# A change to a kernel

A Trainium2 kernel in raw Bass. Each change is traced through the code before it is run; then its result is given, and at the end why.

## The inputs

From the reference program:

~~~python
D_MODEL = 1024
BATCH = 1
SEQ = 1024
DEPTH = 1
DEC_BATCH = 8
DEC_SEQ = 16
PAST_LEN = 512
CHUNK = 64
H_M = 4
DH_M = 256
W_M = H_M * DH_M
H_F = 16
DH_F = 64
W_F = H_F * DH_F
Q_BLOCK = 128
D_PLE = 256
PEER_HEADS = 8
PEER_KEYS = 128
PEER_N = PEER_KEYS * PEER_KEYS
PEER_DQ = 256
PEER_TOPK = 16
PEER_BLOCK = 128
EPS = 1e-6
_IN_SIZES = (W_M, W_M, W_M, W_M, H_M, H_M, W_F, W_F, W_F, H_F, D_MODEL, D_MODEL)
IN_COLS = sum(_IN_SIZES)
kernel_name = 'hybrid_mlstm_fox_peer_stream_step'
_drawn_inputs = setup_inputs
def setup_inputs(seed: int = 0) -> dict:
    key = jax.random.key(seed)
    ks = jax.random.split(key, 32)
    nrm = lambda i, shape, s: jax.random.normal(ks[i], shape, jnp.float32) * s
    D = D_MODEL
    return {
        'x_prompt': nrm(0, (BATCH, SEQ, D), 1.0),
        'x_sample': nrm(1, (DEC_BATCH, DEC_SEQ, D), 1.0),
        'p_prompt': nrm(2, (DEPTH, BATCH, SEQ, D_PLE), 1.0),
        'p_sample': nrm(3, (DEPTH, DEC_BATCH, DEC_SEQ, D_PLE), 1.0),
        'cache_fox_k': nrm(4, (DEPTH, DEC_BATCH, PAST_LEN, H_F, DH_F), 1.0),
        'cache_fox_v': nrm(5, (DEPTH, DEC_BATCH, PAST_LEN, H_F, DH_F), 1.0),
        'cache_fox_logf': jax.nn.log_sigmoid(3.0 + nrm(6, (DEPTH, DEC_BATCH, PAST_LEN, H_F), 0.5)),
        'state_mlstm_C': nrm(7, (DEPTH, DEC_BATCH, H_M, DH_M, DH_M), 0.1),
        'state_mlstm_n': nrm(8, (DEPTH, DEC_BATCH, H_M, DH_M), 0.1),
        'state_mlstm_m': nrm(9, (DEPTH, DEC_BATCH, H_M), 1.0),
        'norm_mix': 1.0 + nrm(10, (DEPTH, D), 0.02),
        'w_in': nrm(11, (DEPTH, D, IN_COLS), D ** -0.5),
        'mlstm_b_i': nrm(12, (DEPTH, H_M), 0.1),
        'mlstm_b_f': 3.0 + nrm(13, (DEPTH, H_M), 0.5),
        'fox_b_f': 3.0 + nrm(14, (DEPTH, H_F), 0.5),
        'w_br_m': nrm(15, (DEPTH, W_M, D), W_M ** -0.5),
        'w_br_f': nrm(16, (DEPTH, W_F, D), W_F ** -0.5),
        'w_out': nrm(17, (DEPTH, D, D), D ** -0.5),
        'norm_ffn': 1.0 + nrm(18, (DEPTH, D), 0.02),
        'peer_w_q': nrm(19, (DEPTH, D, PEER_HEADS * PEER_DQ), D ** -0.5),
        'peer_keys1': nrm(20, (DEPTH, PEER_HEADS, PEER_KEYS, PEER_DQ // 2), (PEER_DQ // 2) ** -0.5),
        'peer_keys2': nrm(21, (DEPTH, PEER_HEADS, PEER_KEYS, PEER_DQ // 2), (PEER_DQ // 2) ** -0.5),
        'peer_u': nrm(22, (DEPTH, PEER_N, D), D ** -0.5),
        'peer_v': nrm(23, (DEPTH, PEER_N, D), PEER_HEADS ** -0.5),
        'norm_ple': 1.0 + nrm(24, (DEPTH, D), 0.02),
        'w_ple_gate': nrm(25, (DEPTH, D, D), D ** -0.5),
        'w_ple_proj': nrm(26, (DEPTH, D_PLE, D), D_PLE ** -0.5),
        'norm_final': 1.0 + nrm(27, (D,), 0.02),
    }
def setup_inputs(seed=0):
    import zlib
    import numpy as np
    out = dict(_drawn_inputs(seed))
    spreads = {}
    factors = {'cache_fox_logf': 4.277, 'norm_ffn': 2.698, 'norm_ple': 48.406, 'norm_final': 9.698}
    for name, (base, spread) in spreads.items():
        noise = np.random.default_rng([zlib.crc32(name.encode()), seed]).standard_normal(out[name].shape)
        drawn = base * np.exp(spread * noise) if base else spread * noise
        out[name] = __import__('jax').numpy.asarray(drawn.astype(out[name].dtype))
    for name, factor in factors.items():
        out[name] = (out[name] * factor).astype(out[name].dtype)
    return out
~~~

## The kernel

This version passes the check below. Parts that the changes do not touch are left out, as marked.

~~~python
from contextlib import ExitStack
import concourse.bass as bass
from concourse import mybir
F32 = mybir.dt.float32
U32 = mybir.dt.uint32
ALU = mybir.AluOpType
ACT = mybir.ActivationFunctionType
AX = mybir.AxisListType
P = 128
D = 1024
KD = D // P
SEQ, NSEQ, DSEQ, PAST = 1024, 8, 16, 512
# ... lines 13 to 16 left out
H_F, DF = 16, 64
# ... lines 18 to 36 left out
class Stage:
# ... lines 38 to 49 left out
    def sb(self, name, shape, dt=F32):
        return self.ctx.enter_context(self.nc.sbuf_tensor(f"{self.tag}_{name}", shape, dt))
    def ps(self, name, shape):
        return self.ctx.enter_context(self.nc.psum_tensor(f"{self.tag}_psum_{name}", shape, F32))
# ... lines 54 to 56 left out
    def pool_sem(self, name):
        return self.ctx.enter_context(self.nc.semaphore(f"{self.tag}_{name}"))
    def sems(self, names):
        return [self.sem(n) for n in names.split()]
# ... lines 61 to 65 left out
class Constants:
    def __init__(self, K, st):
        self.K = K
        self.filled, self.ident_cut, self.shaped, self.cut, self.reduced = st.sems(
            "filled ident_cut shaped cut reduced")
    def pool(self, pool):
        K = self.K
        pool.memset(K["ident"][:], 0.0).then_inc(self.filled, 1)
# ... lines 74 to 80 left out
        blocks = lambda t: t[:].rearrange("p (n j) -> p n j", n=NSEQ)
# ... lines 82 to 113 left out
class Norm:
    XB = 4
    def __init__(self, K, st, x, g_cols, nt, dest):
        self.K, self.x, self.g_cols, self.nt, self.dest = K, x, g_cols, nt, dest
# ... lines 118 to 120 left out
        self.half = [st.ps(f"half{h}", [P, 512]) for h in range(2)]
        self.gain_in, self.squared, self.meaned, self.rooted, self.inverted, self.normed, self.turned, self.stored = (
            st.sems("gain_in squared meaned rooted inverted normed turned stored"))
# ... lines 124 to 178 left out
def stage_front(nc, K, x, g_cols, aT, aT_later, w_in, z):
    with Stage(nc, "proj0") as st:
        U, nt = 3, FIRST
        STEPS = CHUNKS * nt
# ... lines 183 to 188 left out
        summed, read = st.sems("summed read")
# ... lines 190 to 238 left out
        def _(act):
# ... lines 240 to 242 left out
            for j in range(STEPS):
# ... lines 244 to 246 left out
                act.copy(zs[:, j % SLOTS, :], acc[j % SLOTS][:, 0:CW]).then_inc(read, 1)
# ... lines 248 to 266 left out
def stage_project(nc, K, aT, w_in, z, t0, nt, ex, g0, g1, sc, late):
    with Stage(nc, f"proj{t0}") as st:
        U = 3
        STEPS = CHUNKS * nt
# ... lines 271 to 279 left out
        summed, read = st.sems("summed read")
# ... lines 281 to 284 left out
        block = st.ctx.enter_context(nc.Block())
# ... lines 286 to 319 left out
        def _(act):
            for j in range(STEPS):
# ... lines 322 to 324 left out
                act.copy(zs[:, j % SLOTS, :], acc[j % SLOTS][:, 0:CW]).then_inc(read, 1)
# ... lines 326 to 340 left out
def eye_times(dve, K, out, cols, heads):
    return dve.tensor_tensor(out, K["ident"][:].unsqueeze(1).to_broadcast([P, heads, P]), bc(cols, [P, heads, P]),
                             ALU.mult)
class FoxPrompt:
    def __init__(self, nc, K, st, z, T, b0, b1):
        self.K, self.T, self.b0, self.b1 = K, T, b0, b1
        NB = self.NB = b1 - b0
        self.STEPS = H_F * NB
        self.W = b1 * P
        self.SBUFS = 2 if self.W <= 512 else 1
        self.zr = z[P:TOK, :].rearrange("(t p) n -> p t n", p=P)
        self.q, self.k, self.v = (st.sb(n, [P, 2, w, P]) for n, w in (("fq", NB), ("fk", b1), ("fv", b1)))
        self.qT, self.kT = st.sb("fqT", [DF + 1, 2, NB * P]), st.sb("fkT", [DF + 1, 2, b1 * P])
# ... lines 354 to 363 stand in the diff
        self.groups += [(self.k, self.kT, c, min(4, b1 - c), 1.0) for c in range(0, b1, 4)]
        assert len(self.groups) <= NB
        order = [("head", 0, g) for g in range(len(self.groups))]
        for s in range(self.STEPS + 1):
            order += [("head", hd, g) for hd, g in self.heads_at(s)]
            if s >= 1:
                order += [("prob", s - 1, r) for r in range(self.rounds(s - 1))]
        self.use = {key: n for n, key in enumerate(order)}
# ... lines 372 to 377 left out
    def heads_at(self, s):
        hd, g = s // self.NB + 1, s % self.NB
        return [(hd, g)] if hd < H_F and g < len(self.groups) else []
    def blocks(self, s):
        return self.b0 + s % self.NB + 1
    def rounds(self, s):
        return (self.blocks(s) + 3) // 4
    def score_bank(self, s):
        at = s % self.SBUFS * 512
        return self.s_ps[:, at:at + self.blocks(s) * P]
# ... lines 388 to 393 left out
    def sp_v(self, sp, i):
        if i >= 2:
            sp.wait_ge(self.mixed, (2 * i - 2) * self.NB)
        c = C_VF + i * P
        sp.dma_start(self.v[:, i % 2], self.zr[:, 0:self.b1, c:c + P]).then_inc(self.v_in[i % 2], 16)
    def sp_ck(self, sp, hd):
        if hd >= 2:
            sp.wait_ge(self.scored, (hd - 1) * self.NB)
        sp.dma_start(self.kT[DF:DF + 1, hd % 2, :], self.T["nck"][hd:hd + 1, 0:self.W]).then_inc(self.ck_in[hd % 2], 16)
    def sp_y(self, sp, i):
        sp.wait_ge(self.y_ready, (2 * i + 2) * self.NB)
# ... lines 405 to 414 left out
    def sp_step(self, sp, s):
        hd, b = divmod(s, self.NB)
        if b == 0 and 1 <= hd and hd + 1 < H_F:
            self.sp_ck(sp, hd + 1)
        if b == 1 and hd % 2 == 0 and hd >= 2 and hd < H_F:
            self.sp_y(sp, hd // 2 - 1)
            if hd // 2 + 1 < H_F // 2:
                self.sp_v(sp, hd // 2 + 1)
        if b == self.NB - 1 and hd % 2 == 0 and hd // 2 + 2 < H_F // 2:
            self.sp_qk(sp, hd // 2 + 2)
    def sp_last(self, sp):
        self.sp_y(sp, H_F // 2 - 1)
        for s in range(2):
            sp.wait_ge(self.y_out[s], H_F // 4 * 16)
    def pe_head(self, pe, hd, g):
# ... lines 430 to 432 left out
            pe.wait_ge(self.qk_in[i % 2], (i // 2 + 1) * 32)
        b = self.claim(pe, "head", hd, g)
        for c in range(n):
            mm = pe.transpose(b[0:DF, c * P:(c + 1) * P], src[:, i % 2, c0 + c, e * DF:(e + 1) * DF],
                              self.K["ident"][:])
        mm.then_inc(self.t_full, 1)
# ... lines 439 to 445 stand in the diff
        if s >= self.SBUFS:
            pe.wait_ge(self.expd, s - self.SBUFS + 1)
        out, n = self.score_bank(s), self.blocks(s) * P
        for c in range(0, n, 512):
            w = min(512, n - c)
            pe.matmul(out[:, c:c + w], self.qT[:, hd % 2, b * P:(b + 1) * P], self.kT[:, hd % 2, c:c + w],
                      start=True, stop=(c + w != n))
        pe.matmul(out[:, n - P:n], self.K["ident"][:], self.K["mask"][:], start=False, stop=True).then_inc(self.scored, 1)
    def pe_turn(self, pe, s, r):
        pe.wait_ge(self.expd, s + 1)
        b = self.claim(pe, "prob", s, r)
        for c in range(4 * r, min(4 * r + 4, self.blocks(s))):
            mm = pe.transpose(b[:, (c - 4 * r) * P:(c - 4 * r + 1) * P], self.prob[:, s % 2, c * P:(c + 1) * P],
                              self.K["ident"][:])
        mm.then_inc(self.t_full, 1)
    def pe_mix(self, pe, s, r):
        hd = s // self.NB
        i, e = divmod(hd, 2)
        n = self.blocks(s)
# ... lines 465 to 478 stand in the diff
        if s >= 2:
            dve.wait_ge(self.expd, s - 1)
        dve.tensor_reduce(self.nmax[:, s % 2:s % 2 + 1], self.score_bank(s), AX.X, ALU.max, negate=True
                          ).then_inc(self.maxed, 1)
    def dve_y(self, dve, s):
        hd, b = divmod(s, self.NB)
        i, e = divmod(hd, 2)
# ... lines 486 to 495 stand in the diff
        act.wait_ge(self.t_full, self.use["head", hd, g] + 1)
        if hd >= 2:
            act.wait_ge(self.scored, (hd - 1) * self.NB)
        act.mul(dst[0:DF, hd % 2, c0 * P:(c0 + n) * P], self.turns("head", hd, g)[0:DF, 0:n * P], scale).then_inc(self.t_free, 1)
    def act_exp(self, act, s):
        act.wait_ge(self.maxed, s + 1)
# ... lines 502 to 504 left out
        act.activation(self.prob[:, s % 2, 0:self.blocks(s) * P], self.score_bank(s), ACT.Exp,
                       bias=self.nmax[:, s % 2:s % 2 + 1], accum_out=self.total[:, s % 2:s % 2 + 1]).then_inc(self.expd, 1)
    def act_probs(self, act, s, r):
        n = min(4, self.blocks(s) - 4 * r)
        act.wait_ge(self.t_full, self.use["prob", s, r] + 1)
        if s >= 1:
            act.wait_ge(self.mixed, s)
        act.copy(self.probT[:, 4 * r * P:(4 * r + n) * P], self.turns("prob", s, r)[:, 0:n * P]).then_inc(self.t_free, 1)
class MlstmPrompt:
# ... lines 514 to 517 left out
    def __init__(self, nc, K, st, z, gates, C, m, T, c0, c1):
        H, DA = H_M, DM + 1
        self.nc, self.K, self.z, self.gates, self.C, self.m, self.T, self.c0, self.c1 = nc, K, z, gates, C, m, T, c0, c1
# ... lines 521 to 528 left out
        self.den, self.inv = st.sb("mden", [P, 1]), st.sb("minv", [P, 1])
        self.bank = [st.ps(f"m{n}", [P, 512]) for n in range(self.BANKS)]
        self.full = [st.sem(f"m_full{n}") for n in range(self.BANKS)]
        self.free = [st.sem(f"m_free{n}") for n in range(self.BANKS)]
        (self.set_up, self.q_in, self.k_in, self.v_in, self.o_in, self.gates_in, self.x_set, self.dx_set, self.chain,
         self.m_set, self.e1_set, self.dm_set, self.last_set, self.e2_set, self.w1_set, self.w2_set, self.wd_set,
         self.mixed, self.inter_set, self.kw_set, self.c_set, self.y_head, self.o_set, self.y_out, self.outs) = st.sems(
# ... lines 536 to 539 left out
    def group(self, c, name, h=0):
        at = {"sum": 0, "q0": 1, "q1": 2, "k0": 3, "k1": 4, "rows": 5, "last": 6, "rows_m": 7, "s": 8,
# ... lines 542 to 553 left out
    def rows(self, c):
        t = self.c0 + 1 + c
        return slice(t * P, (t + 1) * P)
# ... lines 557 to 590 left out
    def pe_slot(self, pe, c, k):
        K, H, DA = self.K, H_M, DM + 1
        if k == 1:
# ... lines 594 to 596 left out
            pe.matmul(b[:, 0:H], K["tri"][:], self.g8[:, H:2 * H], start=True, stop=True
                      ).then_inc(self.full[n % self.BANKS], 1)
        if k in (2, 3):
            src, come = ((self.q, self.q_in), (self.k, self.k_in))[k - 2]
            pe.wait_ge(come, c * 16 + 16)
            for j in range(2):
                n = self.group(c, ("q0", "q1", "k0", "k1")[2 * (k - 2) + j])
                b = self.claim(pe, n)
                for i in range(4):
                    mm = pe.transpose(b[:, i * P:(i + 1) * P], src[:, (4 * j + i) * P:(4 * j + i + 1) * P], K["ident"][:])
                mm.then_inc(self.full[n % self.BANKS], 1)
        if k in (4, 6):
            if k == 6:
                n = self.group(c, "last")
                b = self.claim(pe, n)
                pe.wait_ge(self.m_set, c + 1)
                pe.matmul(b[:, 0:2 * H], K["last"][:], self.Mm[:], start=True, stop=True
                          ).then_inc(self.full[n % self.BANKS], 1)
            name, ready, ones, d, mask = (("rows", self.dx_set, "ones", self.dx, "mask") if k == 4 else
                                          ("rows_m", self.dm_set, "negones", self.dM, "maskT"))
# ... lines 617 to 619 left out
            pe.matmul(b[:], K[ones][:], d[:].rearrange("p h t -> p (h t)"), start=True, stop=False)
            for h in range(H):
                mm = pe.matmul(b[:, h * P:(h + 1) * P], K["ident"][:], K[mask][:], start=False, stop=(h == H - 1))
# ... lines 623 to 633 left out
        if k >= 10 and k < 26 and k % 4 == 2:
            h = (k - 10) // 4
            if h == 0:
                pe.wait_ge(self.mixed, c + 1)
# ... lines 638 to 681 left out
    def dve_slot(self, dve, c, k):
        K, H, DA = self.K, H_M, DM + 1
# ... lines 684 to 699 left out
        if k == 5:
# ... lines 701 to 705 left out
            if c >= 1:
                self.wait_full(dve, self.group(c - 1, "last"))
# ... lines 708 to 710 left out
            dve.tensor_tensor(self.Mm[:, H:2 * H], self.b[:], self.Mm[:, 0:H], ALU.add).then_inc(self.m_set, 1)
# ... lines 712 to 727 left out
        if k == 9:
# ... lines 729 to 733 left out
            dve.tensor_tensor(self.A[:].rearrange("p h t -> p (h t)"), self.at(n)[:],
                              self.wD[:].rearrange("p h t -> p (h t)"), ALU.mult).then_inc(self.mixed, 1)
            dve.wait_ge(self.mixed, c + 1)
            dve.sem_inc(self.free[n % self.BANKS], 1)
            self.dve_kw(dve, c, 0)
        if k >= 11 and k < 26 and k % 4 == 3:
# ... lines 740 to 743 left out
            dve.tensor_tensor(self.num[:], self.at(n)[:, 0:DA], self.inter[:], ALU.add).then_inc(self.free[n % self.BANKS], 1)
# ... lines 745 to 759 left out
        if k >= 13 and k < 26 and k % 4 == 1:
            h = (k - 13) // 4
            for j in range(2):
                n = self.group(c, ("c0", "c1")[j], h)
                self.wait_full(dve, n)
                dve.scalar_tensor_tensor(out=self.C[:, 2 * h + j, :], in0=self.C[:, 2 * h + j, :], scalar=self.w2[:, h:h + 1],
                                         in1=self.at(n)[:, 0:DA], op0=ALU.mult, op1=ALU.add).then_inc(self.c_set, 1)
# ... lines 767 to 769 left out
    def act_slot(self, act, c, k):
# ... lines 771 to 785 left out
        if k == 7:
            n = self.group(c, "rows_m")
            self.wait_full(act, n)
            if c >= 1:
                act.wait_ge(self.mixed, c)
# ... lines 791 to 815 left out
class Gates:
    def __init__(self, K, st, z, bias, cache_lf, gates, ck_last, T, t0, nt, fx):
        self.K, self.z, self.bias, self.cache_lf, self.gates, self.ck_last, self.T = (
            K, z, bias, cache_lf, gates, ck_last, T)
# ... lines 820 to 823 left out
        self.rows, self.tiles = slice(t0 * P, (t0 + nt) * P), slice(t0, t0 + nt)
        self.f = gates[:, self.tiles, H_M:NG]
        if t0 == 0:
            self.b, self.e = st.sb("gb", [P, NG]), st.sb("ge", [P, nt, NG - H_M])
            self.one, self.lfT = st.sb("gone", [P, PAST + DSEQ]), st.sb("glfT", [H_F, nt * P])
            self.ck, self.nck = st.sb("gck", [H_F, NP]), st.sb("gnck", [H_F, NP])
            self.cs, self.csum, self.ncs = (st.sb(n, [P, PAST + DSEQ]) for n in ("gcs", "gcsum", "gncs"))
        else:
            self.b = fx.probT[:, 0:NG]
            self.e = fx.probT[:, P:P + nt * (NG - H_M)].rearrange("p (t g) -> p t g", t=nt)
            flat = fx.prob[:].rearrange("p s w -> p (s w)")
            self.one, self.lfT = flat[0:H_F, 0:nt * P], flat[0:H_F, nt * P:2 * nt * P]
            self.ck, self.nck = fx.y[:].rearrange("p s b d -> p (s b d)")[0:H_F, 0:NP], self.lfT
        (self.z_in, self.cache_in, self.biased, self.folded, self.expd, self.logd, self.ready, self.turned, self.copied,
         self.rows_out, self.new_in, self.summed, self.nck_out, self.outs) = st.sems(
# ... lines 839 to 851 left out
    def sp_rest(self, sp):
# ... lines 853 to 857 left out
        if self.t0 == 0:
# ... lines 859 to 861 left out
            for n in range(NSEQ):
                sp.dma_start(self.cs[n * H_F:(n + 1) * H_F, PAST:], T["lfT"][:, n * DSEQ:(n + 1) * DSEQ]
# ... lines 864 to 869 left out
    def dve_first(self, dve):
        gates, tiles = self.gates, self.tiles
        one = self.one[0:H_F, 0:self.NP]
        dve.memset(self.one[:], 1.0).then_inc(self.biased, 1)
        dve.wait_ge(self.z_in, 48)
        dve.tensor_tensor(gates[:, tiles, :], gates[:, tiles, :], self.b[:].unsqueeze(1).to_broadcast([P, self.nt, NG]),
                          ALU.add).then_inc(self.biased, 1)
        dve.wait_ge(self.biased, 2)
        dve.scalar_tensor_tensor(out=self.e[:], in0=self.f, scalar=-1.0, in1=self.f, op0=ALU.mult, op1=ALU.min
                                 ).then_inc(self.folded, 1)
# ... lines 880 to 883 left out
        dve.tensor_copy(self.lfT[:], self.tp[0:H_F, 0:self.nt * P]).then_inc(self.copied, 1)
        dve.wait_ge(self.copied, 1)
        dve.tensor_tensor_scan(self.ck[:], one, self.lfT[:, (self.p0 - self.t0) * P:],
                               0.0 if self.t0 == 0 else self.ck_last[:], ALU.mult, ALU.add).then_inc(self.summed, 1)
# ... lines 888 to 890 left out
    def dve_last(self, dve):
        if self.t0 == 0:
            dve.wait_ge(self.cache_in, 16)
            dve.wait_ge(self.new_in, 16 * NSEQ)
            dve.tensor_tensor_scan(self.csum[:], self.one[:, 0:PAST + DSEQ], self.cs[:], 0.0, ALU.mult, ALU.add
# ... lines 896 to 898 left out
    def act_first(self, act):
        act.wait_ge(self.folded, 1)
# ... lines 901 to 903 left out
    def pe_turn(self, pe):
        pe.wait_ge(self.ready, 1)
        for t in range(self.nt):
            mm = pe.transpose(self.tp[0:H_F, t * P:(t + 1) * P], self.gates[:, self.t0 + t, 2 * H_M:NG], self.K["ident"][:])
# ... lines 908 to 912 left out
def stage_attend(nc, K, z, bias, cache_lf, gates, ck_last, C, m, T, b0, b1, ex=None, g0=0, g1=0):
    with Stage(nc, f"att{b0}") as st:
        fx = FoxPrompt(nc, K, st, z, T, b0, b1)
# ... lines 916 to 918 left out
        STEPS = fx.STEPS
        PER_STEP = ml.SLOTS * (b1 - b0) // STEPS
        assert PER_STEP == 2
        slot = lambda s, half: divmod(2 * s + half, ml.SLOTS)
        def hosted(s, half):
            return ex.units(g0, g1, 2 * s + half, 2 * STEPS) if ex and s < STEPS else []
        block = st.ctx.enter_context(nc.Block())
        @block.sync
        def _(sp):
# ... lines 928 to 935 left out
            for s in range(STEPS):
                fx.sp_step(sp, s)
                for half in range(2):
                    ml.sp_step(sp, *slot(s, half))
                    for g, unit in hosted(s, half):
# ... lines 941 to 943 left out
            ga.sp_last(sp)
            if ex:
                ex.rows_end(sp, g1)
        @block.tensor
        def _(pe):
            for g in range(len(fx.groups)):
# ... lines 950 to 967 stand in the diff
        def _(act):
            for g in range(len(fx.groups)):
# ... lines 970 to 981 stand in the diff
                    fx.act_exp(act, s)
                for g, unit in hosted(s, 0):
                    ex.act_unit(act, g, unit)
                if s < STEPS:
                    ml.act_slot(act, *slot(s, 1))
                for g, unit in hosted(s, 1):
# ... lines 988 to 1013 left out
class FoxSample:
    S = PAST + DSEQ
    ST = PAST // P
    STEPS = 2 * NSEQ
    PAIR = 2 * DSEQ
    def __init__(self, nc, K, st, z, T):
        self.K, self.T, self.z = K, T, z
# ... lines 1021 to 1023 left out
        self.vn, self.ck = st.sb("svn", [DSEQ, 2, W_F]), st.sb("sck", [H_F, 2, self.S])
        self.kn, self.qd = st.sb("skn", [P, 2, KD, DSEQ]), st.sb("sqd", [P, 2, 2, 4, 2 * DSEQ])
        self.prob, self.probT = st.sb("sprob", [P, 2, self.S]), st.sb("sprobT", [P, 5 * P])
        self.nmax, self.total, self.inv = (st.sb(n, [P, 2]) for n in ("snmax", "stotal", "sinv"))
        self.y = st.sb("sy", [P, 2, 2 * DF])
        self.s_ps, self.t_ps, self.y_ps = st.ps("ss", [P, 1024]), st.ps("st", [P, 512]), st.ps("sy", [P, 512])
        (self.zeroed, self.qk_in, self.t_full, self.t_free, self.placed, self.scored, self.maxed, self.expd,
         self.inverted, self.mixed, self.y_ready) = st.sems(
# ... lines 1032 to 1042 left out
    def sp_v(self, sp, n):
        if n == 1:
            sp.wait_ge(self.t_full, 4)
        if n >= 2:
            sp.wait_ge(self.mixed, 2 * n - 2)
        sp.dma_start(self.vc[:, n % 2], self.T["cache_v"][n].rearrange("(c p) s -> p c s", p=P)).then_inc(
            self.vc_in[n % 2], 16)
        sp.dma_start(self.vn[:, n % 2], self.z[n * DSEQ:(n + 1) * DSEQ, C_VF:C_FF]).then_inc(self.vc_in[n % 2], 16)
# ... lines 1051 to 1064 left out
    def pool_y(self, pool, s):
        n, f = divmod(s, 2)
        pool.wait_ge(self.y_ready, s + 1)
        for h in range(8):
            c = W_M + (8 * f + h) * DF
            pool.dma_start(self.T["ycat"][n * DSEQ:(n + 1) * DSEQ, c:c + DF],
                           self.y[h * DSEQ:(h + 1) * DSEQ, f, h % 2 * DF:(h % 2 + 1) * DF]).then_inc(self.y_out[f], 16)
# ... lines 1072 to 1074 left out
    def pe_first(self, pe):
        pe.wait_ge(self.qk_in, 32)
        for g in range(4):
# ... lines 1078 to 1080 left out
            for c in range(4):
                at = (g % 2 * 4 + c) * P
                mm = pe.transpose(self.t_ps[:, c * P:(c + 1) * P], src[:, at:at + P], self.K["ident"][:])
            mm.then_inc(self.t_full, 1)
    def pe_scores(self, pe, s):
# ... lines 1086 to 1092 left out
        sel = self.K["headsel"][:, f].rearrange("p h q -> p (h q)")
        old, new = self.s_ps[:, 0:PAST], self.s_ps[:, PAST:self.S]
        for p in range(4):
            at = slice(self.PAIR * p, self.PAIR * (p + 1))
            pe.matmul(old[at], self.qd[:, b, f, p, :], self.kc[:, b, 4 * f + p, :], start=True, stop=False)
        for p in range(4):
            at = slice(self.PAIR * p, self.PAIR * (p + 1))
# ... lines 1100 to 1102 left out
        pe.matmul(new, self.K["ident"][:], self.K["masknew"][:], start=False, stop=True).then_inc(self.scored, 1)
    def pe_turn(self, pe, s, r):
        pe.wait_ge(self.expd, s + 1)
        pe.wait_ge(self.t_free, self.use(s, r))
        if r == 0:
            for c in range(self.ST):
                mm = pe.transpose(self.t_ps[:, c * P:(c + 1) * P], self.prob[:, s % 2, c * P:(c + 1) * P], self.K["ident"][:])
        else:
            mm = pe.transpose(self.t_ps[0:DSEQ, 0:P], self.prob[:, s % 2, PAST:self.S], self.K["ident"][:])
        mm.then_inc(self.t_full, 1)
    def pe_mix(self, pe, s):
# ... lines 1114 to 1118 left out
        if s >= 1:
            pe.wait_ge(self.y_ready, s)
        W = 2 * DF
        for c in range(self.ST):
            for p in range(4):
                at, cols = slice(self.PAIR * p, self.PAIR * (p + 1)), slice(f * 512 + p * W, f * 512 + (p + 1) * W)
                pe.matmul(self.y_ps[at, 0:W], self.probT[:, c * P + at.start:c * P + at.stop], self.vc[:, b, c, cols],
                          start=(c == 0), stop=False)
        for p in range(4):
            at, cols = slice(self.PAIR * p, self.PAIR * (p + 1)), slice(f * 512 + p * W, f * 512 + (p + 1) * W)
            mm = pe.matmul(self.y_ps[at, 0:W], self.probT[0:DSEQ, self.ST * P + at.start:self.ST * P + at.stop],
                           self.vn[:, b, cols], start=False, stop=True)
        mm.then_inc(self.mixed, 1)
# ... lines 1132 to 1136 left out
    def dve_place(self, dve, n):
# ... lines 1138 to 1141 left out
        for f in range(2):
            for e in range(2):
                dve.tensor_copy(self.qd[e * DF:(e + 1) * DF, b, f, :, e * DSEQ:(e + 1) * DSEQ],
                                self.qT[e * DF:(e + 1) * DF, 4 * f:4 * f + 4, t]).then_inc(self.placed, 1)
# ... lines 1146 to 1152 left out
    def dve_y(self, dve, s):
        n, f = divmod(s, 2)
        dve.wait_ge(self.expd, s + 1)
        dve.reciprocal(self.inv[:, f:f + 1], self.total[:, f:f + 1]).then_inc(self.inverted, 1)
        dve.wait_ge(self.inverted, s + 1)
        dve.wait_ge(self.mixed, s + 1)
        if n >= 1:
            dve.wait_ge(self.y_out[f], n * 8 * 16)
        dve.tensor_scalar(self.y[:, f, :], self.y_ps[:, 0:2 * DF], self.inv[:, f:f + 1], None, ALU.mult
                          ).then_inc(self.y_ready, 1)
# ... lines 1163 to 1175 left out
    def act_probs(self, act, s, r):
        act.wait_ge(self.t_full, self.use(s, r) + 1)
        if r == 0:
            if s >= 1:
                act.wait_ge(self.mixed, s)
            act.copy(self.probT[:, 0:PAST], self.t_ps[:]).then_inc(self.t_free, 1)
        else:
            act.copy(self.probT[0:DSEQ, PAST:PAST + P], self.t_ps[0:DSEQ, 0:P]).then_inc(self.t_free, 1)
class MlstmSample:
# ... lines 1185 to 1188 left out
    def __init__(self, nc, K, st, z, gates, T):
        H, DA, N = H_M, DM + 1, NSEQ
        self.K, self.z, self.gates, self.T = K, z, gates, T
# ... lines 1192 to 1200 left out
        self.x, self.b, self.rmax, self.m, self.den, self.inv = (
            st.sb(n, [P, 1]) for n in ("nx", "nb", "nrmax", "nm", "nden", "ninv"))
# ... lines 1203 to 1207 left out
        self.bank = [st.ps(f"n{n}", [P, 512]) for n in range(self.BANKS)]
        self.full = [st.sem(f"n_full{n}") for n in range(self.BANKS)]
        self.free = [st.sem(f"n_free{n}") for n in range(self.BANKS)]
        (self.set_up, self.state_in, self.z_in, self.c_cols, self.gates_in, self.x_set, self.dx_set, self.chain, self.m_set,
         self.e1_set, self.dm_set, self.e2_set, self.w1_set, self.w2_set, self.wd_set, self.wp_set, self.placed, self.mixed,
         self.inter_set, self.kw_set, self.c_set, self.y_head, self.o_set, self.y_out, self.outs) = st.sems(
# ... lines 1214 to 1219 left out
        at = {"sum": 0, "t": 1, "rows": 2, "last": 3, "rows_m": 4, "s": 5, "wp": 6, "n1": 7, "n2": 8, "c0": 9, "c1": 10}[name]
# ... lines 1221 to 1266 left out
    def sp_last(self, sp):
# ... lines 1268 to 1272 left out
        sp.dma_start(self.T["mm_s"], self.m_new[0:P:DSEQ, :]).then_inc(self.outs, 16)
        sp.wait_ge(self.outs, 32)
    def pe_slot(self, pe, i, k):
        K, DA, N = self.K, DM + 1, NSEQ
# ... lines 1277 to 1311 left out
        if k == 9:
# ... lines 1313 to 1318 left out
            pe.wait_ge(self.mixed, i + 1)
# ... lines 1320 to 1354 left out
    def dve_slot(self, dve, i, k):
        K, DA, N = self.K, DM + 1, NSEQ
# ... lines 1357 to 1375 left out
        if k == 4:
# ... lines 1377 to 1380 left out
            if i >= 1:
                self.wait_full(dve, self.group(i - 1, "last"))
# ... lines 1383 to 1385 left out
            dve.tensor_tensor(self.Mm[:, 1:2], self.b[:], self.Mm[:, 0:1], ALU.add).then_inc(self.m_set, 1)
# ... lines 1387 to 1402 left out
        if k == 8:
# ... lines 1404 to 1410 left out
            halves = self.qT[:].rearrange("p j (g e t) -> p j g e t", e=2, t=DSEQ)
# ... lines 1412 to 1419 left out
            dve.tensor_tensor(self.A[:], self.at(n)[:, 0:P], self.wD[:], ALU.mult).then_inc(self.mixed, 1)
            dve.wait_ge(self.mixed, i + 1)
# ... lines 1422 to 1430 left out
        if k == 11:
# ... lines 1432 to 1434 left out
            dve.tensor_tensor(self.num[:], self.at(n)[:, 0:DA], self.inter[:], ALU.add).then_inc(self.free[n % self.BANKS], 1)
# ... lines 1436 to 1446 left out
        if k >= 13 and k < 29 and k % 2 == 1:
            s = (k - 13) // 2
            for j in range(2):
                n = self.group(i, ("c0", "c1")[j], s)
                self.wait_full(dve, n)
                dve.scalar_tensor_tensor(out=C[:, s, j, :], in0=C[:, s, j, :], scalar=self.wc[:, s:s + 1],
                                         in1=self.at(n)[:, 0:DA], op0=ALU.mult, op1=ALU.add).then_inc(self.c_set, 1)
# ... lines 1454 to 1461 left out
    def act_slot(self, act, i, k):
# ... lines 1463 to 1477 left out
        if k == 6:
            n = self.group(i, "rows_m")
            self.wait_full(act, n)
            if i >= 1:
                act.wait_ge(self.mixed, i)
# ... lines 1483 to 1506 left out
        fx = FoxSample(nc, K, st, z, T)
        ml = MlstmSample(nc, K, st, z, gates, T)
        STEPS = fx.STEPS
# ... lines 1510 to 1585 left out
class Choice:
# ... lines 1587 to 1589 left out
    def __init__(self, K, st, sc, scratch, idx, gate, best, where, wheref):
        NB = 2 * PH
        self.K, self.sc, self.scratch, self.idx, self.gate = K, sc, scratch, idx, gate
# ... lines 1593 to 1601 left out
        self.chain, self.sc_read, self.shifted, self.expd, self.chosen = st.sems(
# ... lines 1603 to 1681 left out
        at = slice(tile * EXPERTS, (tile + 1) * EXPERTS)
# ... lines 1683 to 1717 left out
def stage_route(nc, K, x, z, gain_row, w_br_m, w_br_f, w_out, w_q, keys, idx, gate, T, tiles, sc):
    t0, nt = min(tiles), len(tiles)
    with Stage(nc, f"rt{t0}") as st:
# ... lines 1721 to 1724 left out
        yc, yT, gz = st.sb("yc", [P, 2 * D]), st.sb("yT", [P, 2 * KD, P]), st.sb("gz", [P, 2 * D])
# ... lines 1726 to 1733 left out
        bank = [st.ps(f"b{n}", [P, 512]) for n in range(RING)]
        s_ps = st.ps("s", [P, NB * PKEYS])
        (kg_in, ramp_set, y_in, g_in, x_in, gated, merged, squared, meaned, rooted, inverted, xp_set, scored,
         s_out) = st.sems(
# ... lines 1738 to 1918 left out
        def _(act):
            def take(n, dst):
                wait_full(act, n)
                act.copy(dst.rearrange("p c t -> p (c t)"), bank[n % RING][:]).then_inc(free[n % RING], 1)
# ... lines 1923 to 1952 left out
            def scores_out(t):
# ... lines 1954 to 1956 left out
                act.copy(sc[:].rearrange("p b k -> p (b k)"), s_ps[:]).then_inc(s_out, 1)
# ... lines 1958 to 1976 left out
        def _(dve):
            def merge(t, g):
# ... lines 1979 to 1988 left out
                else:
# ... lines 1990 to 1992 left out
                    dve.tensor_tensor(mg[:, c], mg[:, c], gz[:, f], ALU.add).then_inc(merged, 1)
            def add(t, g):
# ... lines 1995 to 2002 left out
                dve.tensor_tensor(h[:, c], bank[n % RING][:], xt[:, c], ALU.add).then_inc(free[n % RING], 1)
            def mean(t):
                dve.wait_ge(squared, t + 1)
                dve.tensor_scalar(ms, ss, 1.0 / D, EPS, ALU.mult, ALU.add).then_inc(meaned, 1)
# ... lines 2007 to 2051 left out
class Experts:
# ... lines 2053 to 2056 left out
    def __init__(self, nc, K, ctx, tile0, nt, idx, gate, uv_tab, T, by_pool=False):
        def sb(name, shape, dt=F32):
            return ctx.enter_context(nc.sbuf_tensor(f"ex{tile0}_{name}", shape, dt))
        def sem(name):
            return ctx.enter_context(nc.semaphore(f"ex{tile0}_{name}"))
        G = self.G
        self.K, self.idx, self.gate, self.uv_tab, self.T = K, idx, gate, uv_tab, T
# ... lines 2064 to 2098 left out
    def dve_end(self, dve, t):
# ... lines 2100 to 2102 left out
        dve.tensor_tensor(self.sum[:], self.acc[:, 0, :], self.acc[:, 1, :], ALU.add).then_inc(self.joined, 1)
    def dve_unit(self, dve, g, unit):
# ... lines 2105 to 2110 left out
        if unit < G:
# ... lines 2112 to 2116 left out
            dve.tensor_tensor_reduce(self.uv[:, slot, 0:D], self.uv[:, slot, 0:D], self.xp[:], 1.0, 0.0, ALU.mult,
                                     ALU.add, self.dot[:, g % 2, j:j + 1]).then_inc(self.dotted, 1)
# ... lines 2119 to 2125 left out
        else:
# ... lines 2127 to 2132 left out
            dve.scalar_tensor_tensor(out=self.acc[:, j % 2, :], in0=self.uv[:, slot, D:2 * D],
                                     scalar=self.wt[:, g % 2, j:j + 1], in1=self.acc[:, j % 2, :],
                                     op0=ALU.mult, op1=ALU.add).then_inc(self.added, 1)
# ... lines 2136 to 2139 left out
    def act_tile(self, act, t):
# ... lines 2141 to 2143 left out
        act.copy(self.xp[:], self.x_next[:]).then_inc(self.xp_set, 1)
# ... lines 2145 to 2147 left out
        act.copy(self.acc[:, 0, :], self.h_next[:]).then_inc(self.acc_set, 1)
# ... lines 2149 to 2194 left out
class Dense:
# ... lines 2196 to 2200 left out
    def __init__(self, nc, K, st, t0, idx, gate, ud, vd, T):
        self.K, self.t0, self.idx, self.gate, self.ud, self.vd, self.T = K, t0, idx, gate, ud, vd, T
# ... lines 2203 to 2212 left out
        (self.iota_set, self.split, self.x_in, self.h_in, self.turned, self.turned_out, self.one1,
         self.spread, self.cleared, self.kept, self.begun, self.scored, self.geluted, self.weighed, self.mixed,
         self.out_set, self.out_done) = st.sems(
# ... lines 2216 to 2246 left out
    def sp_v(self, sp, c, q, fresh):
        if not fresh:
            sp.wait_ge(self.mixed, c - 3)
# ... lines 2250 to 2290 left out
        at = self.idx[:, self.t0 * EXPERTS:(self.t0 + DENSE) * EXPERTS]
# ... lines 2292 to 2309 left out
    def dve_weigh(self, dve, c):
# ... lines 2311 to 2313 left out
        if c >= 4:
            dve.wait_ge(self.mixed, c - 3)
# ... lines 2316 to 2340 left out
    def act_out(self, act):
        act.wait_ge(self.mixed, CH)
        for t in range(DENSE):
            act.copy(self.big[:, t, :], self.banks[t][:]).then_inc(self.out_set, 1)
# ... lines 2345 to 2375 left out
        at = q % 2 * 512
# ... lines 2377 to 2380 left out
    def pe_mix(self, pe, c, q, last):
# ... lines 2382 to 2387 left out
        mm.then_inc(self.mixed, 1)
# ... lines 2389 to 2419 left out
        after = {ROUND * UNITS * (q + 1) // BLK - 1: q for q in range(BLK)}
# ... lines 2421 to 2480 left out
def stage_ple(nc, K, g_cols, w_gate, w_proj, gain_row, pT, T, t0, nt):
    with Stage(nc, f"ple{t0}") as st:
# ... lines 2483 to 2490 left out
        (gain_in, wg_in, wp_in, gb_in, squared, meaned, rooted, inverted, normed, turned, turned_out, gated,
         projected, sig_set, scaled, h3_set, squared3, meaned3, rooted3, inverted3, y_set) = st.sems(
# ... lines 2493 to 2497 left out
        block = st.ctx.enter_context(nc.Block())
        rows = lambda i: slice((t0 + i) * P, (t0 + i + 1) * P)
# ... lines 2500 to 2525 left out
        def _(act):
            def front(i):
# ... lines 2528 to 2544 left out
            front(0)
            for i in range(nt):
                if i + 1 < nt:
                    front(i + 1)
                back(i)
        @block.tensor
        def _(pe):
            def turn(i):
# ... lines 2553 to 2555 left out
                for k in range(KD):
                    mm = pe.transpose(t_ps[:, k * P:(k + 1) * P], en[:, k * P:(k + 1) * P], K["ident"][:])
# ... lines 2558 to 2582 left out
        def _(dve):
            def front(i):
                dve.wait_ge(squared, i + 1)
                dve.tensor_scalar(ms[:, 0:1], ss[:, 0:1], 1.0 / D, EPS, ALU.mult, ALU.add).then_inc(meaned, 1)
# ... lines 2587 to 2595 left out
            def back(i):
# ... lines 2597 to 2603 left out
                dve.tensor_tensor(h3[:], h[:, i % 2, :], sg[:, i % 2, :], ALU.add).then_inc(h3_set, 1)
                dve.wait_ge(squared3, i + 1)
                dve.tensor_scalar(ms[:, 1:2], ss[:, 1:2], 1.0 / D, EPS, ALU.mult, ALU.add).then_inc(meaned3, 1)
# ... lines 2607 to 2614 left out
            front(0)
            dve.wait_ge(gb_in, 16)
            for i in range(nt):
                if i + 1 < nt:
                    front(i + 1)
                back(i)
def trunk_kernel(nc, A, O):
# ... lines 2622 to 2624 left out
    T.update(
        lfT=scratch("lfT", (H_F, P)),
        nck=scratch("nck", (H_F, SEQ)),
        ncs=scratch("ncs", (NSEQ, H_F, PAST + DSEQ)),
        ycat=scratch("ycat", (TOK, W_M + W_F)),
        h=scratch("h", (TOK, D)),
        xp=scratch("xp", (TOK, D)),
        h2=scratch("h2", (TOK, D)),
        W=scratch("W", (NBLK, P, DENSE * P, BLK)),
        cache_kT=A["cache_kT"], cache_v=A["cache_v"], C0=A["C0"], n0=A["n0"], m0=A["m0"],
    )
# ... lines 2636 to 2645 stand in the diff
        idx, gate = sb("idx", [P, NT * EXPERTS + Experts.G], U32), sb("gate", [P, NT * EXPERTS])
        K["ramp"] = sb("ramp", [P, TOPK])
        def right(name, shape):
            return nc.sbuf_tensor(name, shape, F32, side="right")
        def route(tiles, sc):
            stage_route(nc, K, A["x"], z, A["norm_ffn"], A["w_br_m"], A["w_br_f"], A["w_out"], A["w_q"], A["keys"], idx, gate,
                        T, tiles, sc)
        with ExitStack() as front:
            fsb = lambda name, shape: front.enter_context(nc.sbuf_tensor(name, shape, F32))
            gates, ck_last = fsb("gates", [P, NT, NG]), fsb("ck_last", [H_F, 1])
# ... lines 2656 to 2665 stand in the diff
            with ExitStack() as rings:
                ex = Experts(nc, K, rings, 0, HOSTED, idx, gate, A["uv"], T)
                stage_project(nc, K, aT_later, A["w_in"], z, FIRST, NT - FIRST, ex, 0, EARLY, sc_0, FIRST - 1)
                scores_0.close()
                later.close()
                stage_attend(nc, K, z, A["gate_bias"], A["cache_lf"], gates, ck_last, C, m, T, FIRST - 1, PT, ex, EARLY, ex.GROUPS)
            sc_3 = ctx.enter_context(right("sc_3", [P, 2 * PH, PKEYS]))
            route([6, 7, 8, 3, 4, 5], sc_3)
        with ExitStack() as rings:
# ... lines 2675 to 2677 left out
_OUTS = dict(y=(TOK, D), fox_k=(TOK, W_F), fox_v=(TOK, W_F), fox_lf=(TOK, H_F),
             mC_p=(H_M, DM, DM), mn_p=(P, 2 * H_M), mm_p=(1, H_M),
             mC_s=(NSEQ, H_M, DM, DM), mn_s=(P, NSEQ * H_M * 2), mm_s=(NSEQ, H_M))
def kernel(**inputs):
# ... lines 2682 to 2684 left out
    I = {k: np.asarray(v) for k, v in inputs.items()}
# ... lines 2686 to 2688 left out
    laid = dict(
        x=np.concatenate([I["x_sample"].reshape(-1, D), I["x_prompt"].reshape(SEQ, D)]),
        pT=c(np.concatenate([I["p_sample"].reshape(NSEQ * DSEQ, -1), I["p_prompt"].reshape(SEQ, -1)]).T),
        norm_mix=cols(I["norm_mix"]), w_in=slices(I["w_in"][0], CW),
        gate_bias=np.concatenate([I["mlstm_b_i"], I["mlstm_b_f"], I["fox_b_f"]], axis=1),
        cache_lf=c(I["cache_fox_logf"][0].transpose(0, 2, 1).reshape(NSEQ * H_F, PAST)),
# ... lines 2695 to 2718 left out
    def both(a, *tail):
        return a[P:].reshape(1, 1, SEQ, *tail), a[:P].reshape(1, NSEQ, DSEQ, *tail)
    y_p, y_s = both(g["y"], D)
    k_p, k_s = both(g["fox_k"], H_F, DF)
    v_p, v_s = both(g["fox_v"], H_F, DF)
    l_p, l_s = both(g["fox_lf"], H_F)
# ... lines 2725 to 2728 left out
~~~

## The check

Each version is built for the chip and then run in the instruction-level simulator with its race detector on. The run must end, and the outputs must be finite and agree with the reference within bounds. A version can fail by a data race, a semaphore race, a deadlock, NaN or inf, wrong values, a read of memory that it has not written, or a refusal by the build. The simulator fills memory that was never written with NaN and refuses most reads of bytes that still belong to an earlier tile.

## Change 1, to the kernel above

~~~diff
--- before.py
+++ after.py
@@ -354,10 +354,14 @@
         self.prob, self.probT = st.sb("fprob", [P, 2, self.W]), st.sb("fprobT", [P, self.W])
         self.nmax, self.total, self.inv = (st.sb(n, [P, 2]) for n in ("fnmax", "ftotal", "finv"))
         self.y = st.sb("fy", [P, 2, NB, P])
+        self.yT, self.fold = st.sb("fyT", [P, 2, P]), st.sb("ffold", [P, DF])
         self.s_ps, self.y_ps = st.ps("fs", [P, 1024]), st.ps("fy", [P, 512])
         self.t_bank = [st.ps(f"ft{n}", [P, 512]) for n in range(2)]
+        self.yT_ps = [self.y_ps[:, n * P:(n + 1) * P] for n in range(2)]
+        self.sum_ps = [self.y_ps[:, 2 * P + n * DF:2 * P + (n + 1) * DF] for n in range(2)]
         (self.ones_set, self.t_full, self.t_free, self.scored, self.maxed, self.expd, self.inverted, self.mixed,
-         self.y_ready) = st.sems("f_ones_set f_t_full f_t_free f_scored f_maxed f_expd f_inverted f_mixed f_y_ready")
+         self.y_ready, self.y_copied, self.folded) = st.sems(
+            "f_ones_set f_t_full f_t_free f_scored f_maxed f_expd f_inverted f_mixed f_y_ready f_y_copied f_folded")
         self.qk_in, self.ck_in, self.v_in, self.y_out = (
             [st.sem(f"f_{n}{s}") for s in range(2)] for n in ("qk_in", "ck_in", "v_in", "y_out"))
         self.groups = [(self.q, self.qT, c, min(4, NB - c), DF ** -0.5) for c in range(0, NB, 4)]
@@ -439,7 +443,7 @@
     def pe_scores(self, pe, s):
         hd, b = divmod(s, self.NB)
         if s == 0:
-            pe.wait_ge(self.ones_set, 1)
+            pe.wait_ge(self.ones_set, 2)
         if b == 0:
             pe.wait_ge(self.t_free, self.use["head", hd, len(self.groups) - 1] + 1)
             pe.wait_ge(self.ck_in[hd % 2], (hd // 2 + 1) * 16)
@@ -465,14 +469,32 @@
         pe.wait_ge(self.t_free, self.use["prob", s, r] + 1)
         if r == 0:
             pe.wait_ge(self.v_in[i % 2], (i // 2 + 1) * 16)
-            if s >= 1:
-                pe.wait_ge(self.y_ready, s)
+            if s >= 2:
+                pe.wait_ge(self.y_copied, s - 1)
         for c in range(4 * r, min(4 * r + 4, n)):
-            mm = pe.matmul(self.y_ps[:, 0:DF], self.probT[:, c * P:(c + 1) * P],
-                           self.v[:, i % 2, c, e * DF:(e + 1) * DF], start=(c == 0), stop=(c == n - 1))
+            half = slice(c % 2 * DF, (c % 2 + 1) * DF)
+            mm = pe.matmul(self.yT_ps[s % 2][half, :], self.v[:, i % 2, c, e * DF:(e + 1) * DF],
+                           self.probT[:, c * P:(c + 1) * P], start=(c < 2), stop=(c >= n - 2))
         if r == self.rounds(s) - 1:
             mm.then_inc(self.mixed, 1)
+    def halves(self, s):
+        return slice(0, DF if self.blocks(s) == 1 else P)
+    def act_y(self, act, s):
+        act.wait_ge(self.mixed, s + 1)
+        if s >= 2:
+            act.wait_ge(self.folded, s - 1)
+        at = self.halves(s)
+        act.copy(self.yT[at, s % 2, :], self.yT_ps[s % 2][at, :]).then_inc(self.y_copied, 1)
+    def pe_fold(self, pe, s):
+        pe.wait_ge(self.y_copied, s + 1)
+        if s >= 2:
+            pe.wait_ge(self.y_ready, s - 1)
+        at = self.halves(s)
+        pe.matmul(self.sum_ps[s % 2], self.yT[at, s % 2, :], self.fold[at, :], start=True, stop=True
+                  ).then_inc(self.folded, 1)
     def dve_first(self, dve):
+        dve.tensor_tensor(self.fold[:], self.K["ident"][:, 0:DF], self.K["ident"][:, DF:P], ALU.add
+                          ).then_inc(self.ones_set, 1)
         dve.memset(self.qT[DF:DF + 1, :, :], 1.0).then_inc(self.ones_set, 1)
     def dve_max(self, dve, s):
         dve.wait_ge(self.scored, s + 1)
@@ -486,10 +508,10 @@
         dve.wait_ge(self.expd, s + 1)
         dve.reciprocal(self.inv[:, s % 2:s % 2 + 1], self.total[:, s % 2:s % 2 + 1]).then_inc(self.inverted, 1)
         dve.wait_ge(self.inverted, s + 1)
-        dve.wait_ge(self.mixed, s + 1)
+        dve.wait_ge(self.folded, s + 1)
         if i >= 2:
             dve.wait_ge(self.y_out[i % 2], i // 2 * 16)
-        dve.tensor_scalar(self.y[:, i % 2, b, e * DF:(e + 1) * DF], self.y_ps[:, 0:DF], self.inv[:, s % 2:s % 2 + 1],
+        dve.tensor_scalar(self.y[:, i % 2, b, e * DF:(e + 1) * DF], self.sum_ps[s % 2], self.inv[:, s % 2:s % 2 + 1],
                           None, ALU.mult).then_inc(self.y_ready, 1)
     def act_head(self, act, hd, g):
         _, dst, c0, n, scale = self.groups[g]
@@ -950,18 +972,21 @@
                 fx.pe_head(pe, 0, g)
             ga.pe_turn(pe)
             ga.pe_scores(pe)
-            for s in range(STEPS + 1):
+            for s in range(STEPS + 2):
                 if s < STEPS:
                     fx.pe_scores(pe, s)
+                if s >= 2:
+                    fx.pe_fold(pe, s - 2)
+                if s < STEPS:
                     for hd, g in fx.heads_at(s):
                         fx.pe_head(pe, hd, g)
                     ml.pe_slot(pe, *slot(s, 0))
-                if s >= 1:
+                if 1 <= s <= STEPS:
                     for r in range(fx.rounds(s - 1)):
                         fx.pe_turn(pe, s - 1, r)
                 if s < STEPS:
                     ml.pe_slot(pe, *slot(s, 1))
-                if s >= 1:
+                if 1 <= s <= STEPS:
                     for r in range(fx.rounds(s - 1)):
                         fx.pe_mix(pe, s - 1, r)
         @block.scalar
@@ -970,12 +995,14 @@
                 fx.act_head(act, 0, g)
             ga.act_first(act)
             ga.act_probs(act)
-            for s in range(STEPS + 1):
+            for s in range(STEPS + 2):
+                if s >= 2:
+                    fx.act_y(act, s - 2)
                 if s < STEPS:
                     for hd, g in fx.heads_at(s):
                         fx.act_head(act, hd, g)
                     ml.act_slot(act, *slot(s, 0))
-                if s >= 1:
+                if 1 <= s <= STEPS:
                     for r in range(fx.rounds(s - 1)):
                         fx.act_probs(act, s - 1, r)
                 if s < STEPS:
@@ -2636,10 +2663,8 @@
     with ExitStack() as ctx:
         def sb(name, shape, dt=F32):
             return ctx.enter_context(nc.sbuf_tensor(name, shape, dt))
-        K = {n: sb(n, [P, P]) for n in ("ident", "ones", "negones", "mask", "maskT", "tri", "bmask", "bmaskT", "btri",
-                                        "last", "blast")}
+        K = {n: sb(n, [P, P]) for n in ("ident", "ones", "negones", "mask", "maskT", "tri", "last")}
         K["pick"], K["inblock"] = sb("pick", [P, NSEQ]), sb("inblock", [P, NSEQ])
-        K["headsel"] = sb("headsel", [H_F, 2, 8, DSEQ])
         K["masknew"] = sb("masknew", [P, DSEQ])
         K["onesrow"] = sb("onesrow", [1, P])
         K["passed"] = ctx.enter_context(nc.semaphore("passed"))
@@ -2656,10 +2681,15 @@
             C, m = fsb("C", [P, 2 * H_M, DM + 1]), fsb("m", [P, H_M])
             later = front.enter_context(ExitStack())
             aT_later = later.enter_context(nc.sbuf_tensor("aT_later", [P, KD, (NT - FIRST) * P], F32, side="right"))
+            sample = front.enter_context(ExitStack())
+            for n in ("bmask", "bmaskT", "btri", "blast"):
+                K[n] = sample.enter_context(right(n, [P, P]))
+            K["headsel"] = sample.enter_context(right("headsel", [H_F, 2, 8, DSEQ]))
             with nc.sbuf_tensor("aT", [P, KD, FIRST * P], F32) as aT:
                 stage_front(nc, K, A["x"], A["norm_mix"], aT, aT_later, A["w_in"], z)
             stage_attend(nc, K, z, A["gate_bias"], A["cache_lf"], gates, ck_last, C, m, T, 0, FIRST - 1)
             stage_sample(nc, K, z, gates, T)
+            sample.close()
             scores_0 = front.enter_context(ExitStack())
             sc_0 = scores_0.enter_context(right("sc_0", [P, 2 * PH, PKEYS]))
             route([0, 1, 2], sc_0)
~~~

### Trace

1. The diff, hunk by hunk.
- Hunk 1: SBUF `yT` [128,2,128] and `fold` [128,64]. `yT_ps[0..1]` are `y_ps` columns 0:128 and 128:256; `sum_ps[0..1]` are columns 256:320 and 320:384. New semaphores are `y_copied` and `folded`.
- Hunk 2: `pe_scores` waits `ones_set` ≥ 2.
- Hunk 3: `pe_mix` swaps operands, writes `yT_ps[s % 2]` in partition halves, and waits `y_copied` in place of `y_ready`. `halves`, `act_y` and `pe_fold` are new; `dve_first` builds `fold`.
- Hunk 4: `dve_y` waits `folded` and reads `sum_ps[s % 2]`.
- Hunks 5 and 6: the PE and ACT loops run to `STEPS + 2` and call `pe_fold(s - 2)` and `act_y(s - 2)`.
- Hunks 7 and 8: `bmask`, `bmaskT`, `btri`, `blast` and `headsel` move to the right side and are freed after `stage_sample`.

2. Space. A stage gains 1024 + 256 = 1280 bytes per partition. The five moved tensors are 4 × 512 + 1024 = 3072 bytes, freed before the second attend stage. The total cannot be formed from the printed lines. No PSUM tensor is added: `y_ps` is [128,512] fp32, 2 KiB, a single bank, which now holds all four views.

3. Do the moved constants outlive their readers? The printed reader of `headsel` is `FoxSample.pe_scores`, inside `stage_sample`. They are allocated before `stage_front` and closed after `stage_sample`; `sample` is opened after `aT_later` and closed before it. The call site of `Constants` and the readers of the other four are left out.

4. Operands. In `pe_mix` lhsT is `v` [128,64], rhs is `probT` [128,128], and the output is [64,128] starting at partition 0 or 64, a legal column tile position. In `pe_fold` lhsT is `yT` [K,128], rhs is `fold` [K,64], both from partition 0, and the output is [128,64]. `fold[p,j] = ident[p,j] + ident[p,64+j]` is 1 where p = j or p = 64 + j, so the product adds the two halves and transposes them. With one block, `halves` gives 0:64 and `fold[0:64]` is the identity; partitions 64:128 are neither copied nor read.

5. Accumulation flags. For n = 1: c = 0 has start and stop. For n = 3: c = 0 starts the low half, c = 1 starts and stops the high half, c = 2 adds to the low half and stops. The Trainium skill, "PSUM — Partial Sum Buffer", states that a start clears the bits of the bank only on the quadrants written, so c = 1 (quadrants 2, 3) leaves quadrants 0, 1 alone. `pe_fold` has `start=True` on all four quadrants of the bank. In PE program order it stands between `pe_scores` and `pe_head`, while all rounds of one `pe_mix` are consecutive at the end of a trip, so no open group loses its bits. Data of `yT_ps` is kept, since only bits clear.

6. `ones_set`. Two DVE instructions each add 1, and PE waits for 2, which needs both. `pe_fold(0)` at trip 2 follows that wait at trip 0, so `fold` is written before PE reads it. Most of lines 74 to 113, the body of `Constants`, where `ident` is filled, is left out.

7. Same-byte reuse.
- `yT_ps[s % 2]`: mix(2) overwrites slot 0 after `y_copied` ≥ 1, which is `act_y(0)`; the last, mix(STEPS−1), waits STEPS−2, the copy of step STEPS−3.
- SBUF `yT` slot: `act_y(2)` waits `folded` ≥ 1, so fold(0) has read it.
- `sum_ps` slot: fold(2) waits `y_ready` ≥ 1, which is `dve_y(0)`.
- Reads: `act_y(s)` waits `mixed` ≥ s+1, fold(s) waits `y_copied` ≥ s+1, `dve_y(s)` waits `folded` ≥ s+1.
Each counter has one incrementing engine, and every byte range is guarded.

8. Cycles. PE trip s runs scores(s), fold(s−2), heads, turn(s−1), mix(s−1). ACT trip s runs `act_y(s−2)` first. `act_y(s−2)` needs mix(s−2) from PE trip s−1, which needs `act_probs(s−2)` from ACT trip s−1: no cycle. `dve_y(k)` now needs fold(k) from PE trip k+2. The DVE loop is unchanged and left out (lines 988 to 1013), so whether `dve_y(k)` stands ahead of DVE work that PE needs before trip k+2 cannot be traced. fold(k) itself follows only scores(k+2), which waits `expd` ≥ k+3−SBUFS.

9. Is the bank shared by two engines at once? The same page states that two engines on one bank and quadrant collide even at disjoint columns, reads against reads included, and that guards must go by bank and quadrant. The removed wait `pe.wait_ge(self.y_ready, s)` kept PE out of the bank until DVE had read it. Running k = 0:
- fold(0) at PE trip 2 increments `folded` to 1. `dve_y(0)` may then read columns 256:320 on all 128 partitions.
- PE goes on in trip 2 to mix(1), writing columns 128:256 of the same bank. Its waits are `t_free`, `v_in`, and none on `y_copied` since s < 2. None names `y_ready`.
- ACT trip 3 runs `act_y(1)`, reading columns 128:256 after `mixed` ≥ 2; no wait on `y_ready` there either.
- fold(1) at PE trip 3 writes columns 320:384 on all partitions. s < 2, so it has no `y_ready` wait.
The first PE wait on `y_ready` ≥ 1 is fold(2), at trip 4.

10. A middle trip, k = 10. `dve_y(10)` follows `folded` ≥ 11. mix(11) waits `y_copied` ≥ 10, fold(11) waits `y_copied` ≥ 12 and `y_ready` ≥ 10, which is only `dve_y(9)`, and `act_y(11)` waits `mixed` ≥ 12 and `folded` ≥ 10. So by their own waits these three accesses by PE and ACT to the bank are unordered against the DVE read, which covers all four quadrants. The pattern repeats to the last trips: `dve_y(STEPS−2)` against `act_y(STEPS−1)` and fold(STEPS−1).

11. Could an indirect chain close it? PE against ACT is closed: fold(k) waits for `act_y(k)` before mix(k+1), and `act_y(k+1)` waits for mix(k+1), issued after fold(k), with matmuls completing in program order by that page. For DVE, a chain would need a DVE increment after `dve_y(k)` that PE or ACT awaits before mix(k+1), such as `maxed` or an mLSTM slot. That depends on the DVE order, which is left out. In the tail, trips STEPS and STEPS+1 have no `ml` slots and no `act_exp`; mix(STEPS−1) at trip STEPS directly follows fold(STEPS−2), whose `y_ready` wait reaches only `dve_y(STEPS−4)`, and the turns, which wait on ACT counters alone. `dve_y(STEPS−2)` starts only after that fold, and no printed wait ties it to mix(STEPS−1).

12. Weighing. Values, flags and byte-level guards trace clean. The fault shown by the printed lines is the unguarded sharing of the `y_ps` bank between the DVE read in `dve_y` and the PE writes and ACT read of other columns, present at the tail whatever the DVE order. A deadlock through the unchanged DVE loop is possible but rests on unseen lines, as does a refusal for space. The forecast is a PSUM bank conflict reported as a data race.

Verdict before the run: it fails with a data race (chance of passing: 22 in 100).

### Result

The version failed with a data race.

~~~text
PsumBankConflict: PSUM bank conflict (core 0): PE WRITE(att0_psum_fy) and the earlier DVE READ(att0_psum_fy) both use PSUM bank 2, partitions 0-31, and nothing orders them: the earlier instruction is DVE instruction #77 and engine PE is only synchronized with DVE instructions through #74.
Prior Instruction I-2950 : DVE TensorScalarPtr wait:S[att0_f_folded]>=1 out=[dt.float32@att0_fy_set:[[512, 128], [1, 64]]] in=[dt.float32@att0_psum_fy_set+256:[[512, 128], [1, 64]], dt.float32@att0_finv_set:[[2, 128], [1, 1]]] op0=AluOpType.mult reverse0=False op1=AluOpType.bypass reverse1=False apply_transpose=False is_tensor_scalar_addr=False is_scalar_tensor_tensor=False is_tensor_tensor_scan=False negate_second_output=False  update:S[att0_f_y_ready]++1
Current Instruction I-1696 :  PE Matmult wait:S[att0_f_v_in0]>=16 out=[dt.float32@att0_psum_fy_set+128:[[512, 64], [1, 128]]] in=[dt.float32@att0_fprobT_set:[[256, 128], [1, 128]], dt.float32@att0_fv_set:[[512, 128], [1, 64]]] start_tensor_calc=True stop_tensor_calc=True tile_size=(128, 64) tile_position=(0, 0) 
~~~

## Trying a fix

Step 9 found this. The PE write of `att0_psum_fy_set+128` is `pe_mix(1)`; the earlier read at `+256`, DVE #77, is `dve_y(0)`, while PE has synchronized only through #74. `pe_mix(s)` needs a bank-wide wait on `y_ready` ≥ s, which also holds back `act_y(s)` and `pe_fold(s)`.

~~~diff
--- before.py
+++ after.py
@@ -470,6 +470,6 @@
         if r == 0:
             pe.wait_ge(self.v_in[i % 2], (i // 2 + 1) * 16)
-            if s >= 2:
-                pe.wait_ge(self.y_copied, s - 1)
+            if s >= 1:
+                pe.wait_ge(self.y_ready, s)
         for c in range(4 * r, min(4 * r + 4, n)):
             half = slice(c % 2 * DF, (c % 2 + 1) * DF)
~~~

The bank's accesses become one chain: `pe_mix(k)`, `act_y(k)`, `pe_fold(k)`, `dve_y(k)`, `pe_mix(k+1)`. The replaced `y_copied` wait follows from `y_ready`, and no space is added. `pe_fold(k)` precedes `pe_mix(k+1)` in PE order, so the new wait alone makes no cycle. The risk is a deadlock the race hid: `dve_y(k)` may stand before DVE work that PE or ACT needs to reach `pe_fold(k)`, in left-out lines. Passing is more likely than not. Chance of passing: 77 in 100.

The patched version passed the check.

The run confirms that the wait closes the race and that no deadlock lay behind it; the patched version was not run on a chip. The patch cures the fault. It gives up the overlap of `pe_mix(k+1)` with `dve_y(k)`, so the second slots of `yT_ps` and `sum_ps` no longer buy one. The `y_ready` wait in `pe_fold` is now implied and could go.

## Why change 1 failed

The rule comes from the Trainium skill, "PSUM — Partial Sum Buffer": two engines must not use one bank and quadrant at once, even at disjoint columns. Before the change, `pe.wait_ge(self.y_ready, s)` in `pe_mix` kept PE out of the whole bank until the DVE read had ended.

A run on a chip would go wrong whenever the two overlap in time (not run): that page reports a collision error and wrong read data.

The trace in hindsight. Step 9 decided it, naming the reported pair.

Steps 3, 6, 8 and 11 rested on left-out lines: the `Constants` call and body, the readers of `bmask`, `bmaskT`, `btri` and `blast`, the DVE loop, and `claim` inside the turns. The message settles step 11's doubt for k = 0: no indirect chain orders `dve_y(0)` before mix(1). The build accepted the space. The patched version keeps the loops and the `folded` wait and passes, so step 8's possible deadlock through the unseen DVE loop does not occur there.

The other pairs of steps 9 and 10, `act_y(k+1)` and fold(k+1) against `dve_y(k)`, were not reported. The patched version orders them too, because both follow mix(k+1), which waits `y_ready` ≥ k+1.

To carry over. When several engines use one PSUM bank, as here through column slices, list every engine that touches the bank and check that each pair of accesses by different engines on a shared quadrant is ordered, by a wait or by a chain of waits. Guards on byte reuse per slot do not replace a removed wait that kept a whole bank to one engine.
